# A change to a kernel

A Trainium2 kernel in raw Bass. Each change is traced through the code before it is run; then its result is given, and at the end why.

## The inputs

From the reference program:

~~~python
D_MODEL = 1024
BATCH = 1
SEQ = 256
DEPTH = 2
HEAD_DIM = 64
N_MIXERS = 2
DSW_GROUPS = ((128, 1), (512, 4), (2048, 16))
DSW_N_GROUPS = len(DSW_GROUPS)
DSW_HEADS_PER_GROUP = D_MODEL // (2 * HEAD_DIM)
DSW_HEADS = DSW_N_GROUPS * DSW_HEADS_PER_GROUP
DSW_OUT_WIDTH = DSW_HEADS_PER_GROUP * HEAD_DIM
MOBA_HEADS = D_MODEL // HEAD_DIM
MOBA_BLOCK = 256
MOBA_TOPK = 3
MOBA_Q_CHUNK = 32
D_FF = 4 * D_MODEL
REL_BUCKETS = 32
REL_MAX_DISTANCE = 2048
BIAS_HEADS = max(DSW_HEADS, MOBA_HEADS)
N_A_LAYERS = (DEPTH + 1) // 2
N_B_LAYERS = DEPTH // 2
EPS = 1e-6
NEG = -1e30
SCALE = HEAD_DIM ** -0.5
CTX_LEN = 256
GRID_W = 64
ROPE_THETA = 10000.0
QBLK = 128
A_HEADS = (D_MODEL // 2) // HEAD_DIM
A_KV_HEADS = A_HEADS // 4
A_WIDTH = A_HEADS * HEAD_DIM
B_WIDTH = D_MODEL - A_WIDTH
CONV_WIDTH = 31
AB_IN = A_WIDTH + 2 * A_KV_HEADS * HEAD_DIM + 2 * B_WIDTH
C_HEADS = (D_MODEL // 2) // HEAD_DIM
C_KV_HEADS = C_HEADS // 4
C_WIDTH = C_HEADS * HEAD_DIM
WINDOW = 128
def setup_inputs(seed=0):
    out = dict(first_inputs(seed))
    for name, value in second_inputs(seed + 1).items():
        if name != "x":
            out[name + "_2"] = value
    return out
def setup_inputs(seed=0):
    import zlib
    import numpy as np
    out = dict(_drawn_inputs(seed))
    spreads = {}
    factors = {'norm_mix': 4.647,
     'norm_ffn': 3.232,
     'a_q_gain': 8.0,
     'a_k_gain': 8.0,
     'b_q_gain': 8.0,
     'b_k_gain': 8.0,
     'ctx_2': 3.723,
     'mod_b_2': 2.802,
     'ln1_g_2': 8.0,
     'ln2_g_2': 5.759,
     'q_norm_a_2': 8.0,
     'k_norm_a_2': 8.0,
     'conv_b_2': 8.0,
     'conv_ln_g_2': 8.0,
     'conv_ln_b_2': 8.0,
     'q_norm_c_2': 8.0,
     'k_norm_c_2': 22.826,
     'sink_c_2': 8.0,
     'pool_scale_2': 8.0,
     'rt_grp_b_2': 8.0,
     'rt_exp_b_2': 8.0}
    for name, (base, spread) in spreads.items():
        noise = np.random.default_rng([zlib.crc32(name.encode()), seed]).standard_normal(out[name].shape)
        drawn = base * np.exp(spread * noise) if base else spread * noise
        out[name] = jnp.asarray(drawn.astype(out[name].dtype))
    for name, factor in factors.items():
        out[name] = (out[name] * factor).astype(out[name].dtype)
    return out
~~~

## The kernel

This version passes the check below. Parts that the changes do not touch are left out, as marked.

~~~python
from contextlib import ExitStack
import numpy as np
import concourse.bass as bass
from concourse import mybir
def Record(**fields):
    return type("Record", (), fields)
F32, I32, U32 = mybir.dt.float32, mybir.dt.int32, mybir.dt.uint32
ALU, ACT, AX = mybir.AluOpType, mybir.ActivationFunctionType, mybir.AxisListType.X
P = 128
D = 1024
KD = D // P
SEQ = CTX = 256
HD = 64
SCALE = HD ** -0.5
# ... lines 15 to 52 left out
def shape_constants():
# ... lines 54 to 61 left out
    parts["first"] = np.tile(EG - np.arange(EG), (P, 1))
# ... lines 63 to 69 left out
    col = 0
# ... lines 71 to 122 left out
    def tiles(self, n, trips=1):
# ... lines 124 to 141 left out
def build(nc, ins, out):
    ctx = ExitStack()
    with ctx:
# ... lines 145 to 163 left out
        hx = sb("hx", [P, 2, D])
        xn = sb("xn", [P, 2, D])
# ... lines 166 to 171 left out
        modacc = sb("modacc", [P, 4, BANK])
# ... lines 173 to 178 left out
        PS = ctx.enter_context(nc.psum_tensor("PS", [P, 8, BANK], F32))
# ... lines 180 to 182 left out
        ident = C("ident")
        def area(off, *shape):
            n = int(np.prod(shape))
            assert off + n <= ARENA, (off, n)
            a = arena[:, off:off + n]
            if len(shape) == 2:
                return a.rearrange("p (a b) -> p a b", a=shape[0])
            if len(shape) == 3:
                return a.rearrange("p (a b c) -> p a b c", a=shape[0], b=shape[1])
            return a
        XT = area(0, KD, SEQ + CTX)
# ... lines 194 to 203 left out
        rows_d = dram("rows_d", (SEQ + CTX, 4, D))
        mod_d = dram("mod_d", (2, 2, 6 * D))
        R = Ring()
# ... lines 207 to 230 left out
        T_cd, T_cdo = R.tiles(3), R.tiles(2)
# ... lines 232 to 240 left out
        s_const, s_x, s_half = sem("const_loaded"), sem("x_loaded"), sem("first_weight_half_loaded")
        s_set = sem("silu_zeroed_ones_set")
# ... lines 243 to 251 stand in the diff
                           turned=(s.turned, b.turned + 4),
                           done=[(s.out_act, b.out_act + 4), (s.out_dve, b.out_dve + 4)],
                           read=[(s.norm, b.norm + 2), (s.squares, b.squares + 2)])
        def raw_norm_stage(src, gain, added, order, banks, col, inverse_col):
            rooted = int(order is BY_TOKENS)
            s, b = shared("norm", squares=2, root=rooted, norm=rooted, turned=4, out_act=2, out_dve=2)
            return Record(src=src, gain=gain, added=added, order=order, banks=banks, s=s, b=b,
                          total=small[:, col:col + 2], eps2=small[:, col + 2:col + 4], root=small[:, col + 4:col + 6],
                          inverse=small[:, inverse_col:inverse_col + 2],
# ... lines 261 to 265 left out
        def at(eng, *events):
            for s, v in events:
                eng.wait_ge(s, v)
        def pe_norm(pe, n):
            for t in range(2):
                pe.wait_ge(n.s.norm, n.b.norm + t + 1)
                for k in range(KD):
                    col = (k % 2) * SEQ + t * P
                    mm = pe.transpose(PS[:, n.bank + k // 2, col:col + P], xn[:, t, k * P:(k + 1) * P], ident)
                    if t == 1 and k % 2:
                        mm.then_inc(n.s.turned, 1)
        def pe_raw_turn(pe, n, i):
# ... lines 278 to 282 left out
            mm.then_inc(n.s.turned, 1)
        def act_raw_out(act, n, i):
            t, h = n.order[i]
            act.wait_ge(n.s.turned, n.b.turned + i + 1)
# ... lines 287 to 290 left out
        def dve_raw_out(dve, n, i):
            t, h = n.order[i]
            dve.wait_ge(n.s.turned, n.b.turned + i + 1)
# ... lines 294 to 297 left out
        def act_raw_square(act, n, t):
            for h in range(2):
                at(act, *n.added(t, h))
            act.activation(xn[:, t], n.src[:, t], ACT.Square, accum_out=n.total[:, t:t + 1]).then_inc(n.s.squares, 1)
        def act_raw_root(act, n):
            act.wait_ge(n.s.squares, n.b.squares + 2)
            root(act, n.root, n.total, D).then_inc(n.s.root, 1)
        def dve_raw_scales(dve, n):
# ... lines 306 to 308 left out
            dve.reciprocal(n.inverse, n.root).then_inc(n.s.norm, 1)
# ... lines 310 to 317 left out
        def pe_awake(pe, bank, n):
            for _ in range(n):
                pe.matmul(PS[:, bank, :], ones, const[:, 0:BANK], start=True, stop=True)
        def root(act, dst, total, n, eps=None):
# ... lines 322 to 324 left out
        def act_norm_sums(act, n, tiles=(0, 1)):
            for s, v in n.ready:
                act.wait_ge(s, v)
            for t in tiles:
                act_norm_sum(act, n, t)
        def act_norm_sum(act, n, t):
            act.activation(n.squares[t], n.src[:, t], ACT.Square, accum_out=n.total[:, t:t + 1])\
               .then_inc(n.s.squares, 1)
            act.wait_ge(n.s.squares, n.b.squares + t + 1)
            root(act, n.root[:, t:t + 1], n.total[:, t:t + 1], D).then_inc(n.s.root, 1)
# ... lines 335 to 338 left out
        def dve_norm_rows(dve, n):
            own = own_steps(dve)
            at(dve, *n.ready)
            for t in range(2):
                dve.wait_ge(n.s.root, n.b.root + t + 1)
                own(dve.reciprocal(n.inverse[:, t:t + 1], n.root[:, t:t + 1]))
                own.wait()
                dve.tensor_scalar(xn[:, t], n.src[:, t], n.inverse[:, t:t + 1], None, ALU.mult)\
                   .then_inc(n.s.norm, 1)
        def dve_norm(dve, n, between=None):
            dve_norm_rows(dve, n)
            if between:
                between()
            norm_out(dve, n, 1)
        def tile_done(n, t):
            return [(n.s.out_act, n.b.out_act + 2 * (t + 1)), (n.s.out_dve, n.b.out_dve + 2 * (t + 1))]
        def pe_norm_tile(pe, n, t):
            pe.wait_ge(n.s.norm, n.b.norm + t + 1)
# ... lines 357 to 363 stand in the diff
            at(act, *n.tile_ready[t])
            act_norm_sum(act, n, t)
        def dve_norm_tile(dve, n, t):
            own = own_steps(dve)
# ... lines 368 to 374 stand in the diff
                k = 4 * half + i
                src, dst = PS[:, n.bank + half, i * P:(i + 1) * P], n.dst[:, k, t * P:(t + 1) * P]
                g, b = n.gain[:, k:k + 1], n.shift[:, k:k + 1]
                if half == 0:
                    ins = eng.activation(dst, src, ACT.Identity, scale=g, bias=b)
                else:
                    ins = eng.tensor_scalar(dst, src, g, b, ALU.mult, ALU.add)
                if i % 2:
                    ins.then_inc((n.s.out_act, n.s.out_dve)[half], 1)
        def norm_out(eng, n, half):
            for k in range(4 * half, 4 * half + 4):
                if k % 2 == 0:
                    eng.wait_ge(n.s.turned, n.b.turned + k // 2 + 1)
                src, dst = PS[:, n.bank + k // 2, (k % 2) * SEQ:(k % 2 + 1) * SEQ], n.dst[:, k, :]
                g, b = n.gain[:, k:k + 1], None if n.shift is None else n.shift[:, k:k + 1]
                if half == 0:
                    if b is None:
                        eng.activation(dst, src, ACT.Copy, scale=g).then_inc(n.s.out_act, 1)
                    else:
                        eng.activation(dst, src, ACT.Identity, scale=g, bias=b).then_inc(n.s.out_act, 1)
                elif b is None:
                    eng.tensor_scalar(dst, src, g, None, ALU.mult).then_inc(n.s.out_dve, 1)
                else:
                    eng.tensor_scalar(dst, src, g, b, ALU.mult, ALU.add).then_inc(n.s.out_dve, 1)
        def qkv_stage(src, units, normed, squares, rotated=None, hold=False, raw=None, halves=None):
            n = sum(bool(w.qk) for w in units)
            released = 0 if hold else len({id(w.tile) for w in units})
            s, b = shared("heads", product=len(units) - released, square=n, sum=n,
                          root=n, norm=n, turned=n, out=n, value=sum(w.v is not None for w in units))
            q = Record(src=src, units=units, normed=normed, squares=squares, rotated=rotated,
# ... lines 405 to 412 stand in the diff
                    products += 1
                    unit.done = (s.product, b.product + products)
                unit.free = []
                if unit.qk:
                    unit.n, n_qk = n_qk, n_qk + 1
                    unit.free.append((s.norm, b.norm + n_qk))
                if unit.v is not None:
                    n_v += 1
                    unit.free.append((s.value, b.value + n_v))
            q.qks = [u for u in units if u.qk]
            q.done = [(s.out, b.out + n_qk), (s.value, b.value + n_v)]
            return q
        def unit(tile, t, width=BANK, qk=None, v=None, v_src=0):
# ... lines 426 to 432 stand in the diff
                if split:
                    at(pe, q.halves)
                elif w.first:
# ... lines 436 to 444 stand in the diff
                        if split:
                            tile_full(pe, w.tile)
                    mm = pe.matmul(PS[:, u % 4, 0:w.width], q.src[:, k, w.t * P:(w.t + 1) * P],
                                   w8(w.tile, w.width)[:, k, :], start=(k == 0), stop=(k == KD - 1))
                mm.then_inc(w.done[0], 1)
                if behind and u == 0:
                    behind()
                if waiting:
                    pe_turn_heads(pe, q, waiting)
                waiting = w if w.qk else None
            if between:
                between()
            if waiting:
                pe_turn_heads(pe, q, waiting)
        def quad_stage(raw, single, quads, dst_of, normed, squares, buffers, sums, mixed, t1, t2, halves=None):
# ... lines 460 to 471 left out
            s, b0 = shared("heads", product=first + 5 * n_q, square=n_qk, sum=n_qk, root=n_qk, norm=n_qk,
                           turned=n_qk, out=n_qk, value=n_v)
# ... lines 474 to 505 left out
        def pe_quads(pe, q, behind=None):
# ... lines 507 to 657 left out
        def dve_head_norm(dve, q, w, own, between=None):
# ... lines 659 to 670 left out
            if w.n >= 3:
                dve.wait_ge(q.s.turned, q.b.turned + w.n - 2)
            at(dve, w.done)
            dve.tensor_tensor(q.normed[:, w.n % 3, :].rearrange("p (h d) -> p h d", h=8),
                              w.src.rearrange("p (h d) -> p h d", h=8),
                              stat(3, w.n).unsqueeze(2).to_broadcast([P, 8, HD]), ALU.mult).then_inc(q.s.norm, 1)
# ... lines 677 to 701 left out
        def pe_turn_heads(pe, q, w):
            pe.wait_ge(q.s.norm, q.b.norm + w.n + 1)
            if w.n >= 4:
                pe.wait_ge(q.s.out, q.b.out + w.n - 3)
            for j in range(w.qk.pairs):
# ... lines 707 to 713 stand in the diff
                if w.v is not None:
                    n = w.width - w.v_src
                    src = PS[:, u % 4, w.v_src:w.v_src + n]
                    if q.raw is None:
                        act.copy(w.v, src).then_inc(q.s.value, 1)
                    else:
                        act.activation(w.v, src, ACT.Copy, scale=q.raw.inverse[:, w.t:w.t + 1]).then_inc(q.s.value, 1)
                if w.qk:
                    n = w.qk.n * HD
                    if w.n >= 2:
                        act.wait_ge(q.s.sum, q.b.sum + w.n - 1)
                    act.activation(q.squares[:, w.n % 2, 0:n], PS[:, u % 4, 0:n], ACT.Square)\
                       .then_inc(q.s.square, 1)
                    act.wait_ge(q.s.sum, q.b.sum + w.n + 1)
                    if q.raw is not None and w.n == 0:
                        act.wait_ge(q.raw.s.norm, q.raw.b.norm + 1)
                    root(act, stat(2, w.n)[:, 0:w.qk.n], stat(0, w.n)[:, 0:w.qk.n], HD,
                         None if q.raw is None else q.raw.eps2[:, w.t:w.t + 1]).then_inc(q.s.root, 1)
                if waiting:
# ... lines 733 to 738 stand in the diff
            act.wait_ge(q.s.turned, q.b.turned + w.n + 1)
            src = PS[:, 4 + w.n % 4, 0:w.qk.pairs * P].rearrange("p (a b) -> p a b", a=w.qk.pairs)
            if w.qk.gain is None:
                act.copy(w.qk.dst, src).then_inc(q.s.out, 1)
            else:
                act.activation(w.qk.dst, src, ACT.Copy, scale=w.qk.gain).then_inc(q.s.out, 1)
        def stat(i, n):
            return small[:, 16 + (i * 2 + n % 2) * 8:24 + (i * 2 + n % 2) * 8]
        def dve_qkv(dve, q, between=None):
            own = own_steps(dve)
            for u, w in enumerate(q.units):
                if not w.qk:
                    continue
                h = w.qk.n
                dve.wait_ge(q.s.square, q.b.square + w.n + 1)
                dve.tensor_reduce(stat(0, w.n)[:, 0:h],
                                  q.squares[:, w.n % 2, 0:h * HD].rearrange("p (h d) -> p h d", h=h),
                                  AX, ALU.add).then_inc(q.s.sum, 1)
                dve.wait_ge(q.s.root, q.b.root + w.n + 1)
                own(dve.reciprocal(stat(3, w.n)[:, 0:h], stat(2, w.n)[:, 0:h]))
                own.wait()
                if w.n >= 3:
                    dve.wait_ge(q.s.turned, q.b.turned + w.n - 2)
                at(dve, w.done)
                src = PS[:, u % 4, 0:h * HD].rearrange("p (h d) -> p h d", h=h)
                inv = stat(3, w.n)[:, 0:h].unsqueeze(2).to_broadcast([P, h, HD])
                dst = q.normed[:, w.n % 3, 0:h * w.qk.dup * HD].rearrange("p (h c d) -> p h c d", c=w.qk.dup, d=HD)
                if w.qk.rope is None:
                    for c in range(w.qk.dup):
                        ins = dve.tensor_tensor(dst[:, :, c, :], src, inv, ALU.mult)
                    ins.then_inc(q.s.norm, 1)
                    if between:
                        between(u)
                    continue
                straight, crossed = w.qk.rope
                r = [q.rotated[:, i, 0:h * HD].rearrange("p (h d) -> p h d", h=h) for i in range(3)]
                half = HD // 2
                own(dve.tensor_tensor(r[0], src, inv, ALU.mult))
                own.wait()
                own(dve.tensor_tensor(r[1], r[0], straight.unsqueeze(1).to_broadcast([P, h, HD]), ALU.mult))
                for a, b in ((0, half), (half, 0)):
                    own(dve.tensor_tensor(r[2][:, :, a:a + half], r[0][:, :, b:b + half],
                                          crossed[:, a:a + half].unsqueeze(1).to_broadcast([P, h, half]),
                                          ALU.mult))
                own.wait()
                for c in range(w.qk.dup):
                    ins = dve.tensor_tensor(dst[:, :, c, :], r[1], r[2], ALU.add)
                ins.then_inc(q.s.norm, 1)
                if between:
                    between(u)
        def paired_attention(steps, ready, probs, turned, turned_bank, score_bank, score_bufs, out_bank, biased=True,
# ... lines 790 to 793 left out
            s, b = shared("pairs", scores=n, top=tops, exps=2 * n, sink_gap=n * (sinks is not None),
                          sink_exp=n * (sinks is not None), normed=2 * n, turned=sum(copies),
                          copied=sum(copies), values=n, out=n)
# ... lines 797 to 806 left out
        def pe_pairs(pe, a, between=None):
            s, b0, n = a.s, a.b, len(a.steps)
            at(pe, *a.ready)
            for i in range(n + 2):
                if i < n:
                    if i >= a.score_bufs:
                        at(pe, a.read[i - a.score_bufs])
                    for u, col, lhs, rhs in a.steps[i].scores:
                        w = rhs.shape[-1]
                        bank = a.score_bank(i, u) + col // BANK
# ... lines 817 to 821 left out
                if j >= 0:
# ... lines 823 to 826 left out
                    for m in range(blocks):
                        for u in range(2):
                            col = (u * blocks + m) * P
# ... lines 830 to 834 left out
                if 0 <= j < n:
                    blocks = a.steps[j].width // P
                    for m in range(2 * blocks):
# ... lines 838 to 840 left out
                        bank = m // 4
# ... lines 842 to 851 left out
        def pair_scores(a, i, u):
            bank = a.score_bank(i, u)
            return PS[:, bank:bank + 2, :].rearrange("p a b -> p (a b)")[:, 0:a.steps[i].width]
        def act_pairs(act, a, between=None):
            s, b0, n = a.s, a.b, len(a.steps)
            for i in range(n + 1):
                if i < n:
                    for u in range(2):
                        p = a.probs(i, u)
                        if a.biased:
                            act.wait_ge(s.top, b0.top + 2 * i + u + 1)
                            src, scale = p, -1.0
                        else:
# ... lines 865 to 867 left out
                            src, scale = pair_scores(a, i, u), SCALE
# ... lines 869 to 884 left out
        def dve_pairs(dve, a, between=None):
# ... lines 886 to 902 left out
            def plain_tops(i):
                bank = a.score_bank(i, 0)
# ... lines 905 to 928 left out
        def proj_stage(src, units, ready, temp=None, bank=lambda u: u % 8):
# ... lines 930 to 941 left out
        def pe_proj(pe, x, first=0):
# ... lines 943 to 962 left out
        def dve_proj(dve, x, units=None):
# ... lines 964 to 1081 left out
        def dve_ffn(dve, f, rows=None, tail=None, before_last=None, beside=None):
# ... lines 1083 to 1195 left out
        pr_a = proj_stage(lambda k: ot_a[:, k, :], [
            Record(tile=T_awo[0], t=t, terms=[(k, w4(T_awo[0])[:, k, h * BANK:(h + 1) * BANK]) for k in range(4)],
                    res=hx[:, t, h * BANK:(h + 1) * BANK], gate=None) for h in range(2) for t in range(2)],
# ... lines 1199 to 1220 left out
        pr_b = proj_stage(lambda k: ot_b[:, k, :], [
            Record(tile=T_bwo[h], t=t, terms=[(k, w8(T_bwo[h])[:, k, :]) for k in range(8)],
                    res=hx[:, t, h * BANK:(h + 1) * BANK], gate=None) for h in range(2) for t in range(2)],
# ... lines 1224 to 1250 left out
        def pe_token(pe, m, n):
            t, bank = m.token_order[n], m.token_banks[n % 2]
# ... lines 1253 to 1257 left out
        def act_token(act, m, n):
            s, t, bank = m.s, m.token_order[n], m.token_banks[n % 2]
# ... lines 1260 to 1264 left out
        def pe_moe(pe, m):
# ... lines 1266 to 1342 left out
            def middle(e, M):
                for u, gate, up, dn in ((1, M.gate_a, M.up_a, M.down_a), (0, M.gate_b, M.up_b, M.down_b)):
                    pe.wait_ge(s.xT, b0.xT + e + 1)
                    mid_ready(pe, gate)
                    mid_ready(pe, up)
                    gate_up(u, gate, up, mid_done(gate), mid_done(up))
                    tokens_in(1 - u, MID + 1)
                    pe.wait_ge(s.hT, b0.hT + e)
                    pe.wait_ge(s.y_copied, b0.y_copied + e)
                    mid_ready(pe, dn)
                    down(1 - u, dn, mid_done(dn))
                    hidden_turned(e)
                    e += 1
# ... lines 1356 to 1369 left out
            with pe.If(extra > 0):
                with pe.Fori(0, extra) as i:
# ... lines 1372 to 1378 left out
                    turn_h(o.step)
                    pe.wait_ge(o.step, i * STEPS + H_OUT)
# ... lines 1381 to 1389 stand in the diff
                act.activation(m.gexp[:, t, :], m.logits[:, t, 0:EG], ACT.Exp, bias=m.ngtop[:, t:t + 1],
                               accum_out=m.gsum[:, t:t + 1]).then_inc(s.group_exp, 1)
# ... lines 1392 to 1425 left out
            def middle(M):
                for u, gate, dn in ((1, M.gate_a, M.down_a), (0, M.gate_b, M.down_b)):
                    mid_used(act, gate)
                    swish_gate(u, s.swish)
                    mid_used(act, dn)
                    act.wait_ge(s.y_stored[1 - u], b0.y_stored0 + MID * 16)
                    y_out(1 - u, s.y_copied)
# ... lines 1433 to 1455 left out
            if T == 4:
                act_root_table(act)
# ... lines 1458 to 1466 stand in the diff
                step(ins)
                step.wait()
# ... lines 1469 to 1483 left out
            do(dve.tensor_tensor(m.gmark, m.gmark, over(C("first"), shape, 1), ALU.mult))
# ... lines 1485 to 1586 left out
            def middle(e, M):
                for u, up in ((1, M.up_a), (0, M.up_b)):
                    tokens_out(e + 1, 1 - u)
                    dve.wait_ge(s.swish, b0.swish + e + 1)
                    mid_used(dve, up)
                    hidden(u, s.hidden)
                    dve.wait_ge(s.h_turned, b0.h_turned + e + 1)
                    h_out(s.hT)
                    e += 1
# ... lines 1596 to 1610 left out
                    dve.wait_ge(o.step, i * STEPS + H_TURNED)
                    h_out(o.step)
            if first:
# ... lines 1614 to 1624 stand in the diff
        def router_loads(pool, m):
            pool.dma_start(m.rw[:, :, 0:EG], ins["rt_grp_w_2"][m.l].rearrange("(k p) e -> p k e", p=P))\
                .then_inc(m.s.weights, 16)
# ... lines 1628 to 1633 left out
        def pool_moe(pool, m, beside=None, gates_in=None):
# ... lines 1635 to 1638 left out
            def gather(u, blk, done):
                pool.indirect_dma_start(out=Xg[0:CAP, u, :], out_offset=None, in_=tokens_d,
                                        in_offset=bass.IndirectOffsetOnAxis(ap=m.idx[0:CAP, blk:blk + 1], axis=0),
                                        bounds_check=SEQ + CTX - 1, oob_is_err=False).then_inc(done, 16)
            def scatter(u, blk, done):
                pool.indirect_dma_start(out=half_rows,
                                        out_offset=bass.IndirectOffsetOnAxis(ap=m.row[:, blk:blk + 1], axis=0),
                                        in_=Yo[:, u, :], in_offset=None,
                                        bounds_check=8 * (SEQ + CTX) - 1, oob_is_err=False).then_inc(done, 16)
            half_rows = rows_d.rearrange("t j (h c) -> (t j h) c", h=2)
            pool.wait_ge(s.cleared, b0.cleared + 1)
            for e in range(NE + 4):
# ... lines 1651 to 1667 left out
                if e == NE + 2:
                    pool.wait_ge(s.spare_used, b0.spare_used + len(m.spare))
# ... lines 1670 to 1683 left out
            for u in range(2):
                pool.wait_ge(s.y_stored[u], b0.y_stored0 + NE // 2 * 16)
            pool.sem_inc(s.stored, 1)
# ... lines 1687 to 1693 stand in the diff
        v2 = area(13312, 4, P)
        W2 = 15872
        rope_bufs = dict(normed=area(W2, 3, BANK), squares=area(W2 + 1536, 2, BANK),
                         rotated=xn[:, :, :].rearrange("p a b -> p (a b)")[:, 0:3 * BANK]
# ... lines 1698 to 1701 left out
        gates = area(10240, 2, D)
        probs2 = area(W2, 2, 2, BANK)
        probsT2 = [area(W2 + 2048, 2 * BANK)]
        def shift_of(l, j, which):
            c = l * 96 + j * 48 + 24 * which
            return modT[:, c:c + KD]
        def gain_of(l, j, which):
            c = ((l * 2 + j) * 2 + which) * KD
            return modg[:, c:c + KD]
        second = [Record(l=l) for l in range(2)]
        for L in second:
            l = L.l
            L.s, L.b = shared("layer", rope_loaded=48, rope_ready=6, gate1=16 * (2 - l), gate2=16 * (2 - l))
        s_mod = sems("mod", "rows turned copied gain")
        s_cx = sem("ctx_loaded")
        mod_ready = [(s_mod.copied, 1), (s_mod.gain, 4)]
        L = second[0]
        L.nc = norm_stage(cx, XT[:, :, SEQ:SEQ + CTX], gain_of(0, 1, 0), shift_of(0, 1, 0),
                          [(s_cx, 16)] + mod_ready)
        L.nx = norm_stage(hx, XT[:, :, 0:SEQ], gain_of(0, 0, 0), shift_of(0, 0, 0), f_b.done + mod_ready)
        Tq, Tk = T_ab[0:2]
        def attention_units(Tq, Tk, q_tiles, k_tiles, qg, kg):
            us = []
            for t in q_tiles:
                rope = (rope_tab[:, 0, 0, t * HD:(t + 1) * HD], rope_tab[:, 0, 1, t * HD:(t + 1) * HD]) if t < 2 else None
                us.append(unit(Tq, t, qk=heads(8, qT2[:, :, t * P:(t + 1) * P], rope=rope,
                                               gain=None if rope else vcol(qg))))
            for t in k_tiles:
                rope = (rope_tab[:, 1, 0, t * HD:(t + 1) * HD], rope_tab[:, 1, 1, t * HD:(t + 1) * HD]) if t < 2 else None
                us.append(unit(Tk, t, width=256, qk=heads(2, kT2[:, :, t * P:(t + 1) * P], rope=rope, dup=2,
                                                          gain=None if rope else vcol(kg)), v=v2[:, t, :], v_src=P))
            return us
        L.qc = qkv_stage(XT, attention_units(Tq, Tk, (2, 3), (2, 3), "q_norm_a_2", "k_norm_a_2"), hold=True, **rope_bufs)
        L.q = qkv_stage(XT, attention_units(Tq, Tk, (0, 1), (0, 1), "q_norm_a_2", "k_norm_a_2"), **rope_bufs)
        def grouped_steps(tiles, out, keys_of, bias_of=None):
# ... lines 1737 to 1763 left out
        s_conv = sems("conv", "w_rows w_turned w_ready taps diagonal product evicted part pooled mean centred squared var root inverse scaled out")
        CONV_PE, CONV_POOL, CONV_DVE = 3, 2, 2
# ... lines 1766 to 1770 left out
        L.at = second_attention(grouped_steps(4, ot_ab, lambda t: (0, 512) if t < 2 else (SEQ, SEQ + CTX)),
                                L.qc.done + L.q.done + glu_done, 6, biased=False)
        def out_units(T, *groups):
            return [Record(tile=T[h], t=t, terms=[(k, w8(T[h])[:, k, :]) for k in range(8)],
                            res=(hx, cx)[t // 2][:, t % 2, h * BANK:(h + 1) * BANK],
                            gate=gates[:, t // 2, h * BANK:(h + 1) * BANK])
                    for tiles in groups for t in tiles for h in range(2)]
        L.pr = proj_stage(lambda k: ot_ab[:, k, :] if k < 4 else MT[:, k, :], out_units(T_abo, (2, 3), (0, 1)),
                          L.at.done, temp=area(12288, 2, BANK))
        L.nc2 = norm_stage(cx, XT[:, :, SEQ:SEQ + CTX], gain_of(0, 1, 1), shift_of(0, 1, 1),
                           [(L.pr.s.added, L.pr.b.added + 4)])
# ... lines 1782 to 1793 stand in the diff
        pool_w = area(14848, 4, P)
        pooled = xn[:, :, :].rearrange("p a b -> p (a b)")[:, 0:4 * SEQ].rearrange("p (a b) -> p a b", a=4)
# ... lines 1796 to 1798 left out
        pool_steps, pool_base = shared("quads", mixed=1, copied=1)
        sinks = small[:, 128:144].rearrange("p (s h) -> p s h", s=2)
        s_nsinks = sem("sinks_negated")
        L.at = second_attention(
# ... lines 1803 to 1805 left out
        L.pr = proj_stage(lambda k: MT1[:, k, :], out_units(T_cdo, (0, 1)), L.at.done + [(s_pool.out, 4)],
                          temp=area(12288, 2, BANK))
        L.nx2 = norm_stage(hx, XT[:, :, 0:SEQ], gain_of(1, 0, 1), shift_of(1, 0, 1), L.pr.done, bank=5)
        L.nx2.tile_ready = [[(L.pr.s.added, L.pr.b.added + 2 + 2 * t)] for t in range(2)]
# ... lines 1810 to 1816 left out
        RT = 13568
# ... lines 1818 to 1831 left out
        def moe_stage(l, tiles, T):
# ... lines 1833 to 1858 left out
            n, col = 2 * tiles, [RT]
# ... lines 1860 to 1881 left out
            m.regsf, m.regs = take(OVER + 1), take(OVER + 1, dt=I32)
            assert col[0] <= ARENA, col[0]
# ... lines 1884 to 1892 stand in the diff
        vrows = arena[0:VROWS, 11264:11264 + P]
        table = arena[0:BUCKETS, 11400:11400 + A_HEADS]
# ... lines 1895 to 1911 left out
        def vector_loads(eng, loaded, which):
            for dst, src in vector_rows[which]:
                eng.dma_start(dst, src).then_inc(loaded, 16)
# ... lines 1915 to 1930 left out
        def _(sp):
            def load(tile, src, i=0):
                assert tile.first or isinstance(i, int)
                if tile.first:
                    sp.wait_ge(used[tile.slot], use(tile, i))
# ... lines 1936 to 1941 left out
            def ffn_loads(l, T):
                w1, w2, mw = ins["ffn_w1"][l], ins["ffn_w2"][l], ins["mod_w_2"][l]
                def rows(j):
# ... lines 1945 to 1959 left out
            sp.dma_start(hx[:, :, :], ins["x"][0].rearrange("(t p) d -> p t d", p=P)).then_inc(s_x, 16)
            sp.dma_start(const[:, :], ins["shape_table"]).then_inc(s_const, 16)
# ... lines 1962 to 2037 left out
        def _(pe):
# ... lines 2039 to 2154 left out
            at(pe, *tile_done(L0.nx2, 0))
# ... lines 2156 to 2158 left out
            pe_norm_tile(pe, L0.nx2, 1)
            pe_logits(pe, moes[0], (3,))
            at(pe, *L0.nx2.done)
            pe_logits(pe, moes[0], (1,))
# ... lines 2163 to 2172 stand in the diff
            at(pe, (s_band.table, 16), (s_band.weights, 16))
            for g in range(4):
                for t in range(2):
                    mm = pe.matmul(PS[:, g // 2, (g % 2) * SEQ:(g % 2 + 1) * SEQ],
                                   pooled_in[:, t, g * P:(g + 1) * P], pool_tab[:, t, g, :],
                                   start=(t == 0), stop=(t == 1))
            mm.then_inc(s_pool.mean, 1)
            pe.wait_ge(pool_steps.copied, pool_base.copied + 1)
# ... lines 2181 to 2200 left out
        def _(act):
# ... lines 2202 to 2264 left out
            def pool_parts(first, last):
                for k in range(first, min(last, TAPS)):
                    src = glu[:, CONV_POOL, :, k:k + SEQ]
                    if k == 0:
                        act.activation(conv[:, CONV_POOL], src, ACT.Identity, bias=vcol("conv_b_2", CONV_POOL),
                                       scale=convw[:, CONV_POOL, 0:1]).then_inc(s_conv.part, 1)
# ... lines 2271 to 2273 left out
                    act.activation(parts[k % len(parts)].rearrange("p (s t) -> p s t", s=2), src, ACT.Copy,
                                   scale=convw[:, CONV_POOL, k:k + 1]).then_inc(s_conv.part, 1)
# ... lines 2276 to 2288 left out
            for c in range(4):
                act.wait_ge(s_conv.scaled, c + 1)
                act.activation(MT[:, 4 + c, :], conv2[:, c, :], ACT.Silu, bias=vcol("conv_ln_b_2", c),
                               scale=vcol("conv_ln_g_2", c)).then_inc(s_conv.out, 1)
# ... lines 2293 to 2298 left out
            at(act, L0.nc2.turned)
            act_norm_tile(act, L0.nx2, 0)
            norm_tile_out(act, L0.nx2, 0, 0)
            act_norm_tile(act, L0.nx2, 1)
            spare_load(act, moes[0], "up_b", 1)
            act_token(act, moes[0], 0)
# ... lines 2305 to 2318 stand in the diff
               .then_inc(pool_steps.copied, 1)
            act.wait_ge(pool_steps.mixed, pool_base.mixed + 1)
            for g in range(4):
                act.activation(MT1[:, 4 + g, :], PS[:, 2 + g // 2, (g % 2) * SEQ:(g % 2 + 1) * SEQ], ACT.Copy,
                               scale=vcol("pool_scale_2", g)).then_inc(s_pool.out, 1)
# ... lines 2324 to 2338 left out
        def _(dve):
# ... lines 2340 to 2372 left out
            def modulation(l, bank):
                dve.wait_ge(s_mod.turned, l + 1)
                dve.tensor_copy(modT[:, l * 96:(l + 1) * 96], PS[:, bank, 0:96]).then_inc(s_mod.copied, 1)
                dve.wait_ge(s_mod.copied, l + 1)
                for j in range(2):
                    for which in range(2):
                        sc = l * 96 + j * 48 + 24 * which + 8
                        dve.scalar_tensor_tensor(gain_of(l, j, which), modT[:, sc:sc + KD], 1.0,
                                                 vcol(("ln1_g_2", "ln2_g_2")[which], l * KD, KD), ALU.add, ALU.mult)\
                           .then_inc(s_mod.gain, 1)
# ... lines 2383 to 2403 left out
            def rope_tables(L):
                dve.wait_ge(L.s.rope_loaded, L.b.rope_loaded + 48)
                for v in range(2):
                    gain = rope_gain[:, v, :]
                    tab = rope_tab[:, v, 0, :].rearrange("p (t d) -> p t d", t=2)
                    dve.tensor_tensor(tab, rope_src[:, 0, :].rearrange("p (t d) -> p t d", t=2),
                                      gain.unsqueeze(1).to_broadcast([P, 2, HD]), ALU.mult).then_inc(L.s.rope_ready, 1)
                    tab = rope_tab[:, v, 1, :].rearrange("p (t d) -> p t d", t=2)
                    src = rope_src[:, 1, :].rearrange("p (t d) -> p t d", t=2)
                    for a, b in ((0, HD // 2), (HD // 2, 0)):
                        dve.tensor_tensor(tab[:, :, a:a + HD // 2], src[:, :, a:a + HD // 2],
                                          gain[:, b:b + HD // 2].unsqueeze(1).to_broadcast([P, 2, HD // 2]),
                                          ALU.mult).then_inc(L.s.rope_ready, 1)
# ... lines 2417 to 2432 left out
            def tap(n):
                stream, k, c = 1 - n // (CONV_DVE * TAPS), n // CONV_DVE % TAPS, n % CONV_DVE
                src, dst = glu[:, c, stream, k:k + SEQ], conv[:, c, stream, :]
# ... lines 2436 to 2469 left out
            dve.reciprocal(conv_sq[:, 2, :], conv_sq[:, 1, :]).then_inc(s_conv.inverse, 1)
            dve.wait_ge(s_conv.inverse, 1)
# ... lines 2472 to 2476 left out
            dve_norm_rows(dve, L0.nc2)
            dve_proj(dve, L0.pr, range(4, 6))
            norm_out(dve, L0.nc2, 1)
            at(dve, L0.nc2.turned)
            dve_norm_tile(dve, L0.nx2, 0)
            dve_proj(dve, L0.pr, (6,))
            norm_tile_out(dve, L0.nx2, 0, 1)
# ... lines 2484 to 2500 stand in the diff
            dve_pairs(dve, L1.at)
            dve.wait_ge(L1.s.gate1, L1.b.gate1 + 16)
            dve_proj(dve, L1.pr, range(2))
            dve_norm_tile(dve, L1.nx2, 0)
            dve_proj(dve, L1.pr, (2,))
            norm_tile_out(dve, L1.nx2, 0, 1)
            dve_proj(dve, L1.pr, (3,))
            dve_norm_tile(dve, L1.nx2, 1)
            norm_tile_out(dve, L1.nx2, 1, 1)
            dve_moe(dve, moes[1])
        @block.gpsimd
        def _(pool):
            vector_loads(pool, s_vrows_pool, slice(N_VACT, N_VLOADS))
            pool.wait_ge(s_bsb, 2)
            def bias_store(rows, dst):
                for first in range(0, dst.shape[0], 8):
                    src = bass.AP(tensor=rows.tensor, offset=rows.offset + first * ARENA + P - 1,
                                  ap=[[ARENA, 8], [-1, P], [1, SEQ]])
                    pool.dma_start(dst[first:first + 8], src).then_inc(s_bd, 16)
# ... lines 2520 to 2538 left out
            def mod_rows(l):
                pool.dma_start(modrows[0:96, l, :], mod_d[l].rearrange("j (r c) -> (j r) c", c=P))\
                    .then_inc(s_mod.rows, 16)
# ... lines 2542 to 2550 left out
            def rope_loads(L, q_name, k_name):
                pool.dma_start(rope_src.rearrange("p a b -> p (a b)"), ins["shape_rope"]).then_inc(L.s.rope_loaded, 16)
                for v, name in enumerate((q_name, k_name)):
                    pool.dma_start(rope_gain[:, v, :], ins[name][0:1, :].to_broadcast([P, HD]))\
                        .then_inc(L.s.rope_loaded, 16)
            def gate_loads(L, which, streams, sem):
                c = slice((3 * which + 2) * D, (3 * which + 3) * D)
                for j in range(streams):
                    pool.dma_start(gates[:, j, :], mod_d[L.l, j:j + 1, c].to_broadcast([P, D])).then_inc(sem, 16)
            at(pool, *pr_b.done)
            pool.dma_start(cx, ins["ctx_2"][0].rearrange("(t p) d -> p t d", p=P)).then_inc(s_cx, 16)
# ... lines 2562 to 2600 left out
~~~

## The check

Each version is built for the chip and then run in the instruction-level simulator with its race detector on. The run must end, and the outputs must be finite and agree with the reference within bounds. A version can fail by a data race, a semaphore race, a deadlock, NaN or inf, wrong values, a read of memory that it has not written, or a refusal by the build. The simulator fills memory that was never written with NaN and refuses most reads of bytes that still belong to an earlier tile.

## Change 1, to the kernel above

~~~diff
--- before.py
+++ after.py
@@ -243,9 +243,10 @@
         s_own = sem("vector_own_step")
         s_vrows, s_vT, s_vec, s_silu = sem("vec_rows_loaded"), sem("vec_then_bias_rows_turned"), sem("vec_ready"), sem("silu_ready")
         s_diag, s_bsb, s_bd = sem("diag_loaded"), sem("bias_rows_ready"), sem("bias_stored")
-        def norm_stage(src, dst, gain, shift, ready, bank=0, col=0, spare=None):
+        def norm_stage(src, dst, gain, shift, ready, rows=None, bank=0, col=0, spare=None):
             s, b = shared("norm", squares=2, root=2, norm=2, turned=4, out_act=4, out_dve=4)
             return Record(src=src, dst=dst, gain=gain, shift=shift, ready=ready, s=s, b=b, bank=bank,
+                           rows=xn if rows is None else rows,
                            squares=[xn[:, t] if spare is None else spare for t in range(2)],
                            total=small[:, col:col + 2], root=small[:, col + 4:col + 6],
                            inverse=small[:, col + 6:col + 8],
@@ -357,7 +358,7 @@
             if t:
                 at(pe, *tile_done(n, t - 1))
             for k in range(KD):
-                mm = pe.transpose(PS[:, n.bank + k // 4, (k % 4) * P:(k % 4 + 1) * P], xn[:, t, k * P:(k + 1) * P], ident)
+                mm = pe.transpose(PS[:, n.bank + k // 4, (k % 4) * P:(k % 4 + 1) * P], n.rows[:, t, k * P:(k + 1) * P], ident)
                 if k % 4 == 3:
                     mm.then_inc(n.s.turned, 1)
         def act_norm_tile(act, n, t):
@@ -368,7 +369,7 @@
             dve.wait_ge(n.s.root, n.b.root + t + 1)
             own(dve.reciprocal(n.inverse[:, t:t + 1], n.root[:, t:t + 1]))
             own.wait()
-            dve.tensor_scalar(xn[:, t], n.src[:, t], n.inverse[:, t:t + 1], None, ALU.mult).then_inc(n.s.norm, 1)
+            dve.tensor_scalar(n.rows[:, t, :], n.src[:, t], n.inverse[:, t:t + 1], None, ALU.mult).then_inc(n.s.norm, 1)
         def norm_tile_out(eng, n, t, half):
             eng.wait_ge(n.s.turned, n.b.turned + 2 * t + half + 1)
             for i in range(4):
@@ -405,8 +406,8 @@
                         s=s, b=b, raw=raw, halves=halves)
             products = n_qk = n_v = 0
             for u, unit in enumerate(units):
-                unit.first = u == 0 or units[u - 1].tile is not unit.tile
-                unit.last = not hold and (u == len(units) - 1 or units[u + 1].tile is not unit.tile)
+                unit.first = all(w.tile is not unit.tile for w in units[:u])
+                unit.last = not hold and all(w.tile is not unit.tile for w in units[u + 1:])
                 if unit.last:
                     unit.done = (used[unit.tile.slot], unit.tile.first + 1)
                 else:
@@ -426,7 +427,7 @@
             return Record(tile=tile, t=t, width=width, qk=qk, v=v, v_src=v_src)
         def heads(n, dst, gain=None, rope=None, dup=1):
             return Record(n=n, dst=dst, gain=gain, rope=rope, dup=dup, pairs=n * dup // 2)
-        def pe_qkv(pe, q, between=None, behind=None):
+        def pe_qkv(pe, q, between=None, behind=None, ahead=None, middle=None):
             waiting = None
             for u, w in enumerate(q.units):
                 split = u == 0 and q.halves is not None
@@ -436,9 +437,13 @@
                     tile_full(pe, w.tile)
                 if u >= 4:
                     at(pe, *q.units[u - 4].free)
+                if ahead:
+                    ahead(u)
                 if q.raw is not None and u < 2:
                     at(pe, *(q.raw.done if u else q.raw.first))
                 for k in range(KD):
+                    if k == KD // 2 and u == 0 and middle:
+                        middle()
                     if k == KD // 2 and u == 0 and q.raw is not None:
                         pe_raw_turn(pe, q.raw, 2)
                         pe_raw_turn(pe, q.raw, 3)
@@ -707,7 +712,7 @@
                 mm = pe.transpose(PS[:, 4 + w.n % 4, j * P:(j + 1) * P], q.normed[:, w.n % 3, j * P:(j + 1) * P],
                                   ident)
             mm.then_inc(q.s.turned, 1)
-        def act_qkv(act, q):
+        def act_qkv(act, q, between=None):
             waiting = []
             for u, w in enumerate(q.units):
                 at(act, w.done)
@@ -733,6 +738,8 @@
                     act_heads_out(act, q, waiting.pop())
                 if w.qk:
                     waiting.append(w)
+                if between:
+                    between(u)
             if waiting:
                 act_heads_out(act, q, waiting.pop())
         def act_heads_out(act, q, w):
@@ -1381,9 +1388,10 @@
                     pe.wait_ge(o.down_full, (i + 1) * 16)
                     down(0, dn, o.down)
                     pe.wait_ge(o.step, i * STEPS + Y_COPIED)
-        def combine_order(T):
+        def combine_order(tiles):
+            return range(tiles)
             return (2, 3, 0, 1)[4 - T:] if T == 4 else (0, 1)
-        def act_moe(act, m):
+        def act_moe(act, m, after=None):
             s, b0, T = m.s, m.b, m.tiles
             act.wait_ge(s.group_top, b0.group_top + 1)
             for t in range(T):
@@ -1458,9 +1466,11 @@
             act.wait_ge(s.weights_ready, b0.weights_ready + 1)
             for n, t in enumerate(combine_order(T)):
                 act.wait_ge(s.fetched[n], (b0.fetched0, b0.fetched2)[n // 2] + 16)
-                act.activation(fetched[:, n, 0, :], fetched[:, n, 0, :], ACT.Copy, scale=m.wts[:, 0, t:t + 1])\
+                act.activation(fetched[n][:, 0, :], fetched[n][:, 0, :], ACT.Copy, scale=m.wts[:, 0, t:t + 1])\
                    .then_inc(s.weighted, 1)
-        def dve_moe(dve, m, first=None, after=None):
+                if after:
+                    after(n)
+        def dve_moe(dve, m, first=None, ahead=None, after=None):
             s, b0, T, n = m.s, m.b, m.tiles, 2 * m.tiles
             step = own_steps(dve)
             def do(ins):
@@ -1614,11 +1624,13 @@
                 first()
             dve.wait_ge(second[m.l].s.gate2, second[m.l].b.gate2 + 16 * (T // 2))
             for n, t in enumerate(combine_order(T)):
-                res, rows = (hx, cx)[t // 2][:, t % 2, :], fetched[:, n]
+                res, rows = (hx, cx)[t // 2][:, t % 2, :], fetched[n]
                 dve.wait_ge(s.weighted, b0.weighted + n + 1)
                 do(dve.scalar_tensor_tensor(rows[:, 1, :], rows[:, 1, :], m.wts[:, 1, t:t + 1], rows[:, 0, :],
                                             ALU.mult, ALU.add))
                 do(dve.tensor_tensor(rows[:, 1, :], rows[:, 1, :], gates[:, t // 2, :], ALU.mult))
+                if ahead:
+                    ahead(n)
                 dve.tensor_tensor(res, res, rows[:, 1, :], ALU.add).then_inc(s.combined, 1)
                 if after:
                     after(n)
@@ -1687,7 +1699,7 @@
         def fetch_rows(sp, m):
             sp.wait_ge(m.s.stored, m.b.stored + 1)
             for n, t in enumerate(combine_order(m.tiles)):
-                sp.dma_start(fetched[:, n, :, :], rows_d[t * P:(t + 1) * P, 0:2, :]).then_inc(m.s.fetched[n], 16)
+                sp.dma_start(fetched[n], rows_d[t * P:(t + 1) * P, 0:2, :]).then_inc(m.s.fetched[n], 16)
         cx = area(8192, 2, D)
         qT2 = area(10240, 4, SEQ + CTX)
         kT2 = area(12288, 2, SEQ + CTX)
@@ -1782,12 +1794,12 @@
         L.nx2 = norm_stage(hx, XT[:, :, 0:SEQ], gain_of(0, 0, 1), shift_of(0, 0, 1), L.pr.done)
         L.nx2.tile_ready = [[(L.pr.s.added, L.pr.b.added + 6 + 2 * t)] for t in range(2)]
         L = second[1]
-        L.nc = norm_stage(cx, XT[:, :, SEQ:SEQ + CTX], gain_of(1, 1, 0), shift_of(1, 1, 0), [])
-        L.nx = norm_stage(hx, XT[:, :, 0:SEQ], gain_of(1, 0, 0), shift_of(1, 0, 0), [], bank=4, col=8,
-                          spare=area(12544, D))
+        L.nx = norm_stage(hx, XT[:, :, 0:SEQ], gain_of(1, 0, 0), shift_of(1, 0, 0), [], bank=4, col=8)
+        L.nc = norm_stage(cx, XT[:, :, SEQ:SEQ + CTX], gain_of(1, 1, 0), shift_of(1, 1, 0), [], bank=4,
+                          spare=area(12544, D), rows=area(4096, 2, D))
         pooled_in = area(7168, 2, BANK)
         units = attention_units(T_cd[0], T_cd[1], (0, 1), (0, 1, 2, 3), "q_norm_c_2", "k_norm_c_2")
-        units += [unit(T_cd[2], t, v=pooled_in[:, t, :]) for t in range(2)]
+        units[4:4] = [unit(T_cd[2], t, v=pooled_in[:, t, :]) for t in range(2)]
         L.q = qkv_stage(XT, units, **rope_bufs)
         band = area(6144, 2, BANK)
         pool_tab = area(8192, 2, len(POOLS), SEQ)
@@ -1884,9 +1896,11 @@
             return m
         moes = [moe_stage(0, 4, T_moe[0]),
                 moe_stage(1, 2, T_moe[1])]
-        second[1].nc.ready = [(moes[0].s.combined, moes[0].b.combined + 2), (s_mod.copied, 2), (s_mod.gain, 8)]
-        second[1].nx.ready = moes[0].done
-        fetched = area(0, 4, 2, D)
+        combined = [[(moes[0].s.combined, moes[0].b.combined + n + 1)] for n in range(4)]
+        second[1].nx.tile_ready = [combined[0] + [(s_mod.copied, 2), (s_mod.gain, 8)], combined[1]]
+        second[1].nc.tile_ready = combined[2:4]
+        fetched = [area(19352, 2, D), modacc[:, :, :].rearrange("p (a b) c -> p a (b c)", a=2), area(4096, 2, D),
+                   area(6144, 2, D)]
         modrows = modacc[:, 0, 0:2 * P].rearrange("p (a b) -> p a b", a=2)
         convrows = modacc[0:TAPS, 1, :]
         s_out = sem("out_stored")
@@ -2163,10 +2177,23 @@
             for n in range(1, 4):
                 pe_token(pe, moes[0], n)
             pe_moe(pe, moes[0])
-            pe_norm(pe, L1.nc)
-            pe_norm(pe, L1.nx)
-            at(pe, *L1.nx.done)
-            pe_qkv(pe, L1.q)
+            at(pe, *L1.nx.tile_ready[0])
+            pe_awake(pe, 0, 3)
+            pe_norm_tile(pe, L1.nx, 0)
+            pe_awake(pe, 0, 2)
+            def x_then_ctx(u):
+                if u == 0:
+                    at(pe, *tile_done(L1.nx, 0))
+                elif u == 1:
+                    at(pe, *L1.nx.done)
+                elif u == 4:
+                    pe.wait_ge(L1.q.s.out, L1.q.b.out + 2)
+                    pe_norm_tile(pe, L1.nc, 0)
+                elif u == 5:
+                    pe_norm_tile(pe, L1.nc, 1)
+                elif u == 6:
+                    at(pe, *L1.nc.done)
+            pe_qkv(pe, L1.q, ahead=x_then_ctx, middle=lambda: pe_norm_tile(pe, L1.nx, 1))
             at(pe, *L1.q.done)
             pe_pairs(pe, L1.at)
             at(pe, *L1.at.done)
@@ -2305,14 +2332,20 @@
             norm_tile_out(act, L0.nx2, 1, 0)
             for n in range(1, 4):
                 act_token(act, moes[0], n)
-            act_moe(act, moes[0])
-            act_norm_sums(act, L1.nc)
-            act.wait_ge(moes[0].s.combined, moes[0].b.combined + 3)
-            act_norm_sum(act, L1.nx, 0)
-            norm_out(act, L1.nc, 0)
-            act_norm_sums(act, L1.nx, tiles=(1,))
-            norm_out(act, L1.nx, 0)
-            act_qkv(act, L1.q)
+            def first_sum(n):
+                if n == 1:
+                    act_norm_tile(act, L1.nx, 0)
+            act_moe(act, moes[0], after=first_sum)
+            norm_tile_out(act, L1.nx, 0, 0)
+            act_norm_tile(act, L1.nx, 1)
+            norm_tile_out(act, L1.nx, 1, 0)
+            def ctx_beside(u):
+                if u == 0:
+                    act_norm_tile(act, L1.nc, 0)
+                    act_norm_tile(act, L1.nc, 1)
+                elif u in (3, 4):
+                    norm_tile_out(act, L1.nc, u - 3, 0)
+            act_qkv(act, L1.q, between=ctx_beside)
             act_pairs(act, L1.at)
             act.wait_ge(s_pool.mean, 1)
             act.copy(pooled.rearrange("p a b -> p (a b)"), PS[:, 0:2, :].rearrange("p a b -> p (a b)"))\
@@ -2484,17 +2517,25 @@
             dve_proj(dve, L0.pr, (7,))
             dve_norm_tile(dve, L0.nx2, 1)
             norm_tile_out(dve, L0.nx2, 1, 1)
+            def rows_ahead(n):
+                if n == 1:
+                    dve_norm_tile(dve, L1.nx, 0)
             def norms_beside(n):
-                if n == 2:
-                    dve_norm_rows(dve, L1.nc)
-            dve_moe(dve, moes[0], first=lambda: rope_tables(L1), after=norms_beside)
-            at(dve, L1.nc.turned)
-            dve_norm_rows(dve, L1.nx)
-            norm_out(dve, L1.nc, 1)
-            norm_out(dve, L1.nx, 1)
+                if n == 1:
+                    norm_tile_out(dve, L1.nx, 0, 1)
+                    dve_norm_tile(dve, L1.nx, 1)
+                elif n == 2:
+                    norm_tile_out(dve, L1.nx, 1, 1)
+            dve_moe(dve, moes[0], first=lambda: rope_tables(L1), ahead=rows_ahead, after=norms_beside)
             dve.wait_ge(L1.s.rope_ready, L1.b.rope_ready + 6)
-            at(dve, L1.nx.turned)
-            dve_qkv(dve, L1.q)
+            def ctx_beside(u):
+                if u == 0:
+                    dve_norm_tile(dve, L1.nc, 0)
+                    dve_norm_tile(dve, L1.nc, 1)
+                elif u == 3:
+                    norm_tile_out(dve, L1.nc, 0, 1)
+                    norm_tile_out(dve, L1.nc, 1, 1)
+            dve_qkv(dve, L1.q, between=ctx_beside)
             dve.wait_ge(s_band.sinks, 16)
             dve.tensor_scalar(sinks[:, 1, :], sinks[:, 0, :], -1.0, None, ALU.mult).then_inc(s_nsinks, 1)
             dve.wait_ge(s_nsinks, 1)
~~~

### Trace

1. The diff, hunk by hunk.
- `norm_stage` gains `rows` (default `xn`). `pe_norm_tile` and `dve_norm_tile` use `n.rows`.
- `qkv_stage`: `first`/`last` now search all units of a tile.
- `pe_qkv` gains `ahead` and `middle`; `act_qkv` gains `between`.
- `combine_order` returns `range(tiles)`. `act_moe` gains `after`, `dve_moe` gains `ahead`. `fetched` becomes a list.
- Layer 1: `nx` is created before `nc`, both at bank 4. `nc` gets `spare=area(12544, D)` and `rows=area(4096, 2, D)`. Pool units move to places 4 and 5.
- `fetched` is now at 19352, `modacc`, 4096 and 6144; readiness is per tile.
- PE, ACT and DVE bodies of layer 1 are rewritten around these hooks.

2. Shapes and names. `modacc` is [P,4,512]; `"p (a b) c -> p a (b c)", a=2` gives [P,2,1024], equal to `rows_d[..., 0:2, :]`. The other three are also [P,2,1024]. `area(19352, 2, D)` ends at 21400; `ARENA` is left out, so the assert cannot be evaluated here. `rows` stands before `bank` in the signature, but every printed caller that passes `bank` does so by keyword.

3. Combine order. n=0..3 now means t=0..3. ACT scales with `m.wts[:, 0, t:t+1]`, DVE with `m.wts[:, 1, t:t+1]`, the fetch uses the same n,t pair, and `combined[n]` is `b.combined + n + 1`. `nx` takes n 0,1 (hx) and `nc` takes n 2,3 (cx). Consistent.

4. Shared norm counters. Bases follow creation: `nx`, then `nc`. ACT squares run nx0, nx1, nc0, nc1; DVE norms run likewise; PE turns likewise. Each tile gives turned +2, out_act +2 and out_dve +2 (i=1 and i=3), so four per stage, as reserved. No count can be met by the wrong stage.

5. Can the MoE tail stall? ACT: weighted 1, weighted 2, then `act_norm_tile(nx,0)` waits combined 1. DVE n=0 needs only weighted 1 and gives it. DVE n=1 needs weighted 2, already given, then `ahead(1)` waits root 1, which ACT supplies. PE waits norm 1, turns tile 0, and DVE finishes combined 2 and enters `after(1)`: `norm_tile_out(nx,0,1)` waits turned 2. It then waits root 2. ACT reaches that after weighted 3 and 4 (fetches only), its own half of tile 0, and combined 2. DVE n=2 follows, and `after(2)` waits turned 4, made by `middle` inside unit 0 at k=4. PE gets there with `tile_done(nx,0)` and the full T_cd[0]; neither is shown to need DVE n=2. No cycle.

6. Does `nx` tile 1 survive? `rotated` is `xn` columns 0 to 1535, so it overwrites both rows. The old `at(dve, L1.nx.turned)` is gone. DVE's first rotated write follows `q.square + 1`, which follows ACT's wait for unit 0's product. That product completes after the `middle` transposes in PE order (MATMULs start and complete in program order, as the Trainium skill's TensorE page states). Closed by `at(act, w.done)`.

7. Early qkv work beside combines 2 and 3. ACT's square of unit 0 writes 17408..17919 while DVE may still read `m.wts`, `gates`, `fetched[2]` and `fetched[3]`. The printed areas are 4096..8191 and 10240..12287, hence disjoint. `m.wts` lies somewhere above 13568, on a left-out line. ACT then waits for `sum`, produced only after `dve_moe`, so nothing else goes early. In particular `qT2`, which overlays `gates`, is written after unit 0's norm on DVE, after the last gate read, which `do` waited for.

8. PSUM in units 0..8. Products use banks 0..3; turned heads n=0..5 use 4,5,6,7,4,5. `nx` sits in 4,5. Head 0 is turned in iteration 1, after `at(pe, *L1.nx.done)`. `nc` tile 0 goes into 4,5 at u=4 after `q.s.out + 2`, so heads 0 and 1 are evacuated. Head 3 goes to bank 7. Tile 1 at u=5 waits `tile_done(nc,0)`. Heads 4 and 5 are turned after `L1.nc.done` at u=6. The open group in bank 0 during `middle` is untouched, since transposes land in 4,5 and `first_mm` clearing is per bank.

9. `pe_awake` writes bank 0 after combined 1, which implies the fetch, `stored`, and all y copies. Unit 0 follows on the same engine. No reader remains.

10. Deadlock in the ctx part? ACT `between(0)` computes nc sums after `sum` 1 and root 1. DVE `between(0)` follows its norm 1 and waits those roots. PE at u=4 needs out 2: ACT gives out(head 0) at u=1 and out(head 1) at u=2, whose turns come in PE iterations 1 and 2. DVE at u=3 gives norm 4, then waits nc turned 2: PE's u=4 ahead does not need norm 4. PE iteration 4 turns head 3 after norm 4, given before the hook. PE u=5 needs out_act 2 (ACT `between(3)`) and out_dve 2 (DVE first call at u=3). DVE's second call waits turned 4, which u=5 gives. ACT u=4 waits p0's product, copies it, takes head 3, then waits turned 3, also from u=5. PE u=6 needs both halves, both coming. It ends.

11. Unit order. T_cd[1] is first at u=2 and last at u=7; T_cd[2] first at 4, last at 5; three releases, five product increments, matching `product=len(units) - released`. Bank reuse: u=4 waits norm 1, u=6 waits norm 3 and value 1. `q.done` counts six values.

12. `nc` rows 4096..6143 were `fetched[2]`. DVE writes them only after `nc` roots, which follow combined 3 and 4. Spare 12544..13567 overlays `kT2` and `v2[:, 0:2]`; those are written by ACT from u=2 on, after ACT's own `wait_ge(n.s.squares, ...)`. `pooled_in` (7168) is written at u=4, after combined 4.

13. Gains on DVE: `dve_norm_tile` no longer waits mod counters, yet root 1 follows ACT's wait on `(s_mod.copied, 2), (s_mod.gain, 8)`. Covered.

14. Unseen waits. Loads of `band` (6144, over `fetched[3]`) and `pool_tab` (8192, over `cx`) are left out. If they wait on `nc`, they hold; a wait on `nx` alone would now be too early, because `nx` no longer comes last. Whether 19352..21399 and `modacc` are dead when `stored` fires is likewise on left-out lines, `modrows` for layer 1 included.

15. Weighing. Every printed chain closes. The riskiest new access is the transposition of `nc` into banks 4,5 in the middle of qkv, closed by `pe.wait_ge(L1.q.s.out, L1.q.b.out + 2)` and `at(pe, *L1.nc.done)`. The residue is a possible race in unseen loads over `cx` or the new `fetched` places. The forecast is that the version passes.

Verdict before the run: it passes the check (chance of passing: 75 in 100).

### Result

The version passed the check. It also gave the right result on a Trainium2 chip.

## Why change 1 passed

A near version deadlocked:

~~~text
DeadlockException: Deadlock detected!
simulate(): machine quiescent with 53 timeline(s) still parked — deadlock:
  core 0 I-10818: parked on SemWait { wait: SyncWait { sync_type: semaphore, id: 232, ant_name: Some("moe_combined"), wait_mode: sem_ge_imm, wait_value: Some(4), wait_reg: None }, receive_overhead_ns: 8 }
  core 0 I-4507: parked on SemWait { wait: SyncWait { sync_type: semaphore, id: 126, ant_name: Some("norm_norm"), wait_mode: sem_ge_imm, wait_value: Some(13), wait_reg: None }, receive_overhead_ns: 29 }
[cut]
~~~

From that version to this one:

~~~diff
--- before.py
+++ after.py
@@ -1795,7 +1795,7 @@
         L.nx2.tile_ready = [[(L.pr.s.added, L.pr.b.added + 6 + 2 * t)] for t in range(2)]
         L = second[1]
+        L.nx = norm_stage(hx, XT[:, :, 0:SEQ], gain_of(1, 0, 0), shift_of(1, 0, 0), [], bank=4, col=8)
         L.nc = norm_stage(cx, XT[:, :, SEQ:SEQ + CTX], gain_of(1, 1, 0), shift_of(1, 1, 0), [], bank=4,
                           spare=area(12544, D), rows=area(4096, 2, D))
-        L.nx = norm_stage(hx, XT[:, :, 0:SEQ], gain_of(1, 0, 0), shift_of(1, 0, 0), [], bank=4, col=8)
         pooled_in = area(7168, 2, BANK)
         units = attention_units(T_cd[0], T_cd[1], (0, 1), (0, 1, 2, 3), "q_norm_c_2", "k_norm_c_2")
~~~

The place most easily broken is the shared norm counting. `norm_stage` takes its bases from `shared("norm", squares=2, root=2, norm=2, ...)`, so bases follow the order of the calls. The rule comes from the code: stages must be created in the order in which the engines run them. Here `L.nx` is created before `L.nc`, and ACT, DVE and PE all start with `L1.nx`.

The near version only swaps those calls. `L.nx` then has a base 2 higher, while its first tile still makes the first increment. In `act_norm_sum`, the square raises `squares` by 1. The wait for `n.b.squares + t + 1` then needs 3 above the old base, so ACT parks. No root is taken, DVE stays in `dve_norm_tile` before its `then_inc(n.s.norm, 1)`, and PE stays in `pe_norm_tile`. The wait on `norm_norm` for 13 is likely PE's. DVE sits in the `ahead(1)` hook, before the second combine, so `moe_combined` cannot reach 4. The owner of that parked wait is not named.

The old kernel created `nc` first and also ran it first, which protected it. After the change, the interleaved bank 4 and 5 uses are kept apart by `pe.wait_ge(L1.q.s.out, L1.q.b.out + 2)` and `at(pe, *L1.nc.done)`.

The trace in hindsight. The forecast was right. Step 4 decided it: bases follow creation, `nx` then `nc`, and each tile gives turned +2, out_act +2, out_dve +2. Steps 5 and 10 then show that the hooks end.

Step 8 is false in "PSUM in units 0..8": six attention units and two pool units make eight, 0..7. Its banks and waits stand.

Steps 2, 7 and 14 rested on left-out lines: the size of the arena, the place of `m.wts`, the loads over `cx`, and the new `fetched` places. The passing run settles the build's size assert and shows no race in the simulator. The chip run gave the right result.

To carry over. When a change reorders stages that draw bases from one shared counter, check that the creation order equals the order in which each engine makes the increments and waits, tile by tile.
